# Expert stage: block-list addressing and the waits that precede its DMAs

A Trainium2 kernel in raw Bass, reviewed for correctness before it was run.

## The reference

~~~python
import jax, jax.numpy as jnp
from jax import lax
import numpy as np
D_MODEL = 1024
BATCH = 1
SEQ = 128
DEPTH = 1
DEC_BATCH = 1
DEC_SEQ = 512
PAST_LEN = 128
GRID_W = 64
N_BRANCH = 4
BRANCH_WIDTH = D_MODEL // 4
FT_GROUPS = 4
FT_GROUP = BRANCH_WIDTH // FT_GROUPS
RW_HEAD = 64
RW_HEADS = BRANCH_WIDTH // RW_HEAD
RW_LORA_W = 32
RW_LORA_A = 32
RW_LORA_G = 64
RW_GN_EPS = 64e-5
GLA_HEADS = 4
GLA_DV = BRANCH_WIDTH // GLA_HEADS
GLA_DK = GLA_DV // 2
GLA_KEY_WIDTH = GLA_HEADS * GLA_DK
GLA_RANK = 16
GLA_TAU = 16.0
GLA_CHUNK = 64
CONV_W = 3
N_EXPERTS = 64
EXPERT_FF = 256
SHARED_FF = 256
TOP_K = 8
N_GROUPS = 8
TOPK_GROUPS = 4
ROUTED_SCALE = 2.5
MOE_BLOCK = 128
NORM_EPS = 1e-6
IN_SIZES = (BRANCH_WIDTH,
            BRANCH_WIDTH, BRANCH_WIDTH, BRANCH_WIDTH,
            2 * RW_LORA_W, 2 * RW_LORA_A, RW_LORA_G,
            GLA_KEY_WIDTH, GLA_KEY_WIDTH, BRANCH_WIDTH,
            2 * GLA_RANK, BRANCH_WIDTH,
            BRANCH_WIDTH, BRANCH_WIDTH, BRANCH_WIDTH,
            N_BRANCH * D_MODEL)
IN_WIDTH = sum(IN_SIZES)
kernel_name = 'hybrid_fourier_rwkv7_gla_conv_moe_dit_step'
def rmsnorm(x, g):
    xf = x.astype(jnp.float32)
    y = xf * lax.rsqrt(jnp.mean(xf * xf, axis=-1, keepdims=True) + NORM_EPS)
    return (y * g).astype(x.dtype)
def swiglu(x, w_gate, w_up, w_down):
    return (jax.nn.silu(x @ w_gate) * (x @ w_up)) @ w_down
def ada_modulation(cvec, w_mod, b_mod):
    m = jax.nn.silu(cvec) @ w_mod + b_mod
    return jnp.split(m[:, None, :], 6, axis=-1)
def fourier_mixer(u, grid):
    B, L, _ = u.shape
    uf = u.astype(jnp.float32).reshape(B, L, FT_GROUPS, FT_GROUP)
    if grid:
        rows = L // GRID_W
        y = jnp.fft.fftn(uf.reshape(B, rows, GRID_W, FT_GROUPS, FT_GROUP), axes=(1, 2, 4), norm='ortho').real
    else:
        y = jnp.fft.fftn(uf, axes=(1, 3), norm='ortho').real
    return y.reshape(B, L, BRANCH_WIDTH)
def rwkv7_scan(r, w, k, v, a, b, s0):
    def step(S, xs):
        rt, wt, kt, vt, at, bt = xs
        sa = jnp.einsum('bhvk,bhk->bhv', S, at)
        S = S * wt[:, :, None, :] + sa[..., None] * bt[:, :, None, :] + vt[..., None] * kt[:, :, None, :]
        return S, jnp.einsum('bhvk,bhk->bhv', S, rt)
    xs = tuple(jnp.swapaxes(t, 0, 1) for t in (r, w, k, v, a, b))
    s_final, y = lax.scan(step, s0, xs)
    return jnp.swapaxes(y, 0, 1), s_final
def rwkv7_mixer(r, k, v, w_dn, a_dn, g_dn, p, s0):
    B, L, _ = r.shape
    f32 = jnp.float32
    heads = lambda t: t.reshape(B, L, RW_HEADS, RW_HEAD)
    r, k, v = r.astype(f32), k.astype(f32), v.astype(f32)
    w_dn = w_dn.astype(f32).reshape(B, L, 2, RW_LORA_W)
    a_dn = a_dn.astype(f32).reshape(B, L, 2, RW_LORA_A)
    kk = heads(k * p['rw_k_k'])
    kk = kk / jnp.maximum(jnp.sqrt(jnp.sum(kk * kk, axis=-1, keepdims=True)), 1e-12)
    rh, vh = heads(r), heads(v)
    ys, bonus, finals = [], [], []
    for d in range(2):
        log_w = -jax.nn.softplus(-(p['rw_w0'][d] + jnp.tanh(w_dn[:, :, d]) @ p['rw_w_up'][d])) - 0.5
        decay = heads(jnp.exp(-jnp.exp(log_w)))
        a = jax.nn.sigmoid(p['rw_a0'][d] + a_dn[:, :, d] @ p['rw_a_up'][d])
        kd = heads(k * (1.0 + (a - 1.0) * p['rw_k_a']))
        seq = (rh, decay, kd, vh, -kk, kk * heads(a))
        if d == 1:
            seq = tuple(jnp.flip(t, axis=1) for t in seq)
        y, s_final = rwkv7_scan(*seq, s0[:, d])
        ys.append(jnp.flip(y, axis=1) if d == 1 else y)
        bonus.append(jnp.sum(rh * kd * p['rw_r_k'], axis=-1, keepdims=True) * vh)
        finals.append(s_final)
    y = ys[0] + ys[1]
    mu = jnp.mean(y, axis=-1, keepdims=True)
    var = jnp.mean(jnp.square(y - mu), axis=-1, keepdims=True)
    y = ((y - mu) * lax.rsqrt(var + RW_GN_EPS)).reshape(B, L, BRANCH_WIDTH) * p['rw_ln_w'] + p['rw_ln_b']
    y = y + (bonus[0] + bonus[1]).reshape(B, L, BRANCH_WIDTH)
    g = jax.nn.sigmoid(g_dn.astype(f32)) @ p['rw_g_up']
    return y * g, jnp.stack(finals, axis=1)
def to_chunks(t):
    B, L, H, X = t.shape
    return jnp.transpose(t.reshape(B, L // GLA_CHUNK, GLA_CHUNK, H, X), (1, 0, 3, 2, 4))
def gla_chunked(q, k, v, log_a, s0):
    B, L, H, _ = q.shape
    qc, kc, vc, lc = to_chunks(q), to_chunks(k), to_chunks(v), to_chunks(log_a)
    b = jnp.cumsum(lc, axis=3)
    causal = jnp.tril(jnp.ones((GLA_CHUNK, GLA_CHUNK), dtype=bool))
    rel = jnp.where(causal[:, :, None], b[..., :, None, :] - b[..., None, :, :], -jnp.inf)
    scores = jnp.einsum('nbhik,nbhjk,nbhijk->nbhij', qc, kc, jnp.exp(rel))
    o_intra = jnp.einsum('nbhij,nbhjv->nbhiv', scores, vc)
    b_last = b[..., -1:, :]
    q_dec = qc * jnp.exp(b)
    k_dec = kc * jnp.exp(b_last - b)
    chunk_decay = jnp.exp(b_last[..., 0, :])
    def step(S, xs):
        qd, kd, vv, cd = xs
        o = jnp.einsum('bhik,bhkv->bhiv', qd, S)
        S = S * cd[..., None] + jnp.einsum('bhjk,bhjv->bhkv', kd, vv)
        return S, o
    s_final, o_inter = lax.scan(step, s0, (q_dec, k_dec, vc, chunk_decay))
    o = o_intra + o_inter
    return jnp.transpose(o, (1, 0, 3, 2, 4)).reshape(B, L, H, -1), s_final
def gla_mixer(q, k, v, a_dn, g, p, s0):
    B, L, _ = q.shape
    f32 = jnp.float32
    q = q.astype(f32).reshape(B, L, GLA_HEADS, GLA_DK) * (GLA_DK ** -0.5)
    k = k.astype(f32).reshape(B, L, GLA_HEADS, GLA_DK)
    v = v.astype(f32).reshape(B, L, GLA_HEADS, GLA_DV)
    a_dn = a_dn.astype(f32).reshape(B, L, 2, GLA_RANK)
    outs, finals = [], []
    for d in range(2):
        log_a = jax.nn.log_sigmoid(a_dn[:, :, d] @ p['gla_a_up'][d] + p['gla_a_b'][d]) / GLA_TAU
        seq = (q, k, v, log_a.reshape(B, L, GLA_HEADS, GLA_DK))
        if d == 1:
            seq = tuple(jnp.flip(t, axis=1) for t in seq)
        o, s_final = gla_chunked(*seq, s0[:, d])
        outs.append(jnp.flip(o, axis=1) if d == 1 else o)
        finals.append(s_final)
    o = outs[0] + outs[1]
    o = o * lax.rsqrt(jnp.mean(o * o, axis=-1, keepdims=True) + NORM_EPS)
    o = o.reshape(B, L, BRANCH_WIDTH) * p['gla_norm'] * jax.nn.silu(g.astype(f32))
    return o, jnp.stack(finals, axis=1)
def short_conv_mixer(b, c, x, w):
    z = c * x
    zp = jnp.pad(z, ((0, 0), (1, 1), (0, 0)))
    return b * (w[0] * zp[:, :-2] + w[1] * zp[:, 1:-1] + w[2] * zp[:, 2:])
def token_mixing(h, p, s_rwkv, s_gla, grid):
    B, L, _ = h.shape
    cuts = np.cumsum(IN_SIZES)[:-1].tolist()
    (ft_u, rw_r, rw_k, rw_v, rw_wd, rw_ad, rw_gd,
     gl_q, gl_k, gl_v, gl_ad, gl_g,
     sc_b, sc_c, sc_x, merge_logits) = jnp.split(h @ p['w_in'], cuts, axis=-1)
    y_ft = fourier_mixer(ft_u, grid)
    y_rw, fin_rwkv = rwkv7_mixer(rw_r, rw_k, rw_v, rw_wd, rw_ad, rw_gd, p, s_rwkv)
    y_gl, fin_gla = gla_mixer(gl_q, gl_k, gl_v, gl_ad, gl_g, p, s_gla)
    y_sc = short_conv_mixer(sc_b, sc_c, sc_x, p['conv_w'])
    branches = jnp.stack([t.astype(h.dtype) for t in (y_ft, y_rw, y_gl, y_sc)], axis=2)
    proj = jnp.einsum('blnc,ncd->blnd', branches, p['w_branch'])
    gates = jax.nn.sigmoid(merge_logits.reshape(B, L, N_BRANCH, D_MODEL))
    merged = jnp.sum(gates * proj, axis=2)
    return merged @ p['w_out'], fin_rwkv, fin_gla
def routed_experts(t, idx, gate, wg, wu, wd):
    T, K = idx.shape
    D = t.shape[-1]
    A = T * K
    flat_e = idx.reshape(A)
    order = jnp.argsort(flat_e)
    e_sorted = flat_e[order]
    counts = jnp.bincount(flat_e, length=N_EXPERTS)
    starts = jnp.cumsum(counts) - counts
    padded = (counts + MOE_BLOCK - 1) // MOE_BLOCK * MOE_BLOCK
    pad_end = jnp.cumsum(padded)
    pad_start = pad_end - padded
    slot = pad_start[e_sorted] + (jnp.arange(A) - starts[e_sorted])
    n_blocks = -(-A // MOE_BLOCK) + N_EXPERTS
    P = n_blocks * MOE_BLOCK
    slot_tok = jnp.full((P,), T, jnp.int32).at[slot].set((order // K).astype(jnp.int32))
    slot_gate = jnp.zeros((P,), t.dtype).at[slot].set(gate.reshape(A)[order])
    blk_expert = jnp.minimum(jnp.searchsorted(pad_end, jnp.arange(n_blocks) * MOE_BLOCK, side='right'), N_EXPERTS - 1)
    t_pad = jnp.concatenate([t, jnp.zeros((1, D), t.dtype)], axis=0)
    def block(args):
        tok, g, e = args
        xb = t_pad[tok]
        hb = jax.nn.silu(xb @ wg[e]) * (xb @ wu[e])
        return (hb @ wd[e]) * g[:, None]
    yb = lax.map(block, (slot_tok.reshape(n_blocks, MOE_BLOCK), slot_gate.reshape(n_blocks, MOE_BLOCK), blk_expert))
    out = jnp.zeros((T + 1, D), yb.dtype).at[slot_tok].add(yb.reshape(P, D))
    return out[:T]
def moe_ffn(h, p):
    B, L, D = h.shape
    t = h.reshape(B * L, D)
    T = t.shape[0]
    scores = jax.nn.sigmoid((t @ p['w_router']).astype(jnp.float32))
    sel = scores + p['b_router'].astype(jnp.float32)
    grp_score = jnp.sum(lax.top_k(sel.reshape(T, N_GROUPS, N_EXPERTS // N_GROUPS), 2)[0], axis=-1)
    _, top_g = lax.top_k(grp_score, TOPK_GROUPS)
    gmask = jnp.sum(jax.nn.one_hot(top_g, N_GROUPS, dtype=jnp.float32), axis=1) > 0
    emask = jnp.repeat(gmask, N_EXPERTS // N_GROUPS, axis=-1)
    _, idx = lax.top_k(jnp.where(emask, sel, -jnp.inf), TOP_K)
    w = jnp.take_along_axis(scores, idx, axis=-1)
    w = w / jnp.sum(w, axis=-1, keepdims=True) * ROUTED_SCALE
    routed = routed_experts(t, idx, w.astype(t.dtype), p['we_gate'], p['we_up'], p['we_down'])
    shared = swiglu(t, p['ws_gate'], p['ws_up'], p['ws_down'])
    return (routed + shared).reshape(B, L, D)
def trunk_layer(x, mods, p, s_rwkv, s_gla, grid):
    shift_a, scale_a, gate_a, shift_f, scale_f, gate_f = mods
    h = rmsnorm(x, p['g_norm_mix']) * (1.0 + scale_a) + shift_a
    mix, fin_rwkv, fin_gla = token_mixing(h, p, s_rwkv, s_gla, grid)
    x = x + (gate_a * mix).astype(x.dtype)
    h = rmsnorm(x, p['g_norm_ffn']) * (1.0 + scale_f) + shift_f
    x = x + (gate_f * moe_ffn(h, p)).astype(x.dtype)
    return x, fin_rwkv, fin_gla
def setup_inputs(seed: int = 0) -> dict:
    key = jax.random.key(seed)
    ks = iter(jax.random.split(key, 48))
    nrm = lambda shape, s: jax.random.normal(next(ks), shape, jnp.float32) * s
    D = D_MODEL
    BW = BRANCH_WIDTH
    return {
        'x_prompt': nrm((BATCH, SEQ, D), 1.0),
        'x_sample': nrm((DEC_BATCH, DEC_SEQ, D), 1.0),
        'state_rwkv': nrm((DEC_BATCH, DEPTH, 2, RW_HEADS, RW_HEAD, RW_HEAD), 0.1),
        'state_gla': nrm((DEC_BATCH, DEPTH, 2, GLA_HEADS, GLA_DK, GLA_DV), 0.1),
        'c': nrm((DEC_BATCH, D), 1.0),
        'c_ctx': nrm((D,), 1.0),
        'w_mod': nrm((DEPTH, D, 6 * D), 0.5 * D ** -0.5),
        'b_mod': nrm((DEPTH, 6 * D), 0.02),
        'g_norm_mix': 1.0 + nrm((DEPTH, D), 0.05),
        'g_norm_ffn': 1.0 + nrm((DEPTH, D), 0.05),
        'w_in': nrm((DEPTH, D, IN_WIDTH), D ** -0.5),
        'rw_w0': nrm((DEPTH, 2, BW), 0.5),
        'rw_w_up': nrm((DEPTH, 2, RW_LORA_W, BW), RW_LORA_W ** -0.5),
        'rw_a0': nrm((DEPTH, 2, BW), 0.5),
        'rw_a_up': nrm((DEPTH, 2, RW_LORA_A, BW), RW_LORA_A ** -0.5),
        'rw_g_up': nrm((DEPTH, RW_LORA_G, BW), RW_LORA_G ** -0.5),
        'rw_k_k': 0.85 + nrm((DEPTH, BW), 0.05),
        'rw_k_a': 1.0 + nrm((DEPTH, BW), 0.05),
        'rw_r_k': nrm((DEPTH, RW_HEADS, RW_HEAD), 0.1),
        'rw_ln_w': 1.0 + nrm((DEPTH, BW), 0.05),
        'rw_ln_b': nrm((DEPTH, BW), 0.02),
        'gla_a_up': nrm((DEPTH, 2, GLA_RANK, GLA_KEY_WIDTH), GLA_RANK ** -0.5),
        'gla_a_b': nrm((DEPTH, 2, GLA_KEY_WIDTH), 0.5),
        'gla_norm': 1.0 + nrm((DEPTH, BW), 0.05),
        'conv_w': nrm((DEPTH, CONV_W, BW), 0.5),
        'w_branch': nrm((DEPTH, N_BRANCH, BW, D), BW ** -0.5),
        'w_out': nrm((DEPTH, D, D), D ** -0.5),
        'w_router': nrm((DEPTH, D, N_EXPERTS), D ** -0.5),
        'b_router': nrm((DEPTH, N_EXPERTS), 0.01),
        'we_gate': nrm((DEPTH, N_EXPERTS, D, EXPERT_FF), D ** -0.5),
        'we_up': nrm((DEPTH, N_EXPERTS, D, EXPERT_FF), D ** -0.5),
        'we_down': nrm((DEPTH, N_EXPERTS, EXPERT_FF, D), EXPERT_FF ** -0.5),
        'ws_gate': nrm((DEPTH, D, SHARED_FF), D ** -0.5),
        'ws_up': nrm((DEPTH, D, SHARED_FF), D ** -0.5),
        'ws_down': nrm((DEPTH, SHARED_FF, D), SHARED_FF ** -0.5),
        'g_final': 1.0 + nrm((D,), 0.05),
    }
def reference(x_prompt, x_sample, state_rwkv, state_gla, c, c_ctx,
              w_mod, b_mod, g_norm_mix, g_norm_ffn, w_in,
              rw_w0, rw_w_up, rw_a0, rw_a_up, rw_g_up, rw_k_k, rw_k_a, rw_r_k, rw_ln_w, rw_ln_b,
              gla_a_up, gla_a_b, gla_norm, conv_w, w_branch, w_out,
              w_router, b_router, we_gate, we_up, we_down, ws_gate, ws_up, ws_down, g_final):
    f32 = jnp.float32
    layers = [dict(w_mod=w_mod[l], b_mod=b_mod[l], g_norm_mix=g_norm_mix[l], g_norm_ffn=g_norm_ffn[l],
                   w_in=w_in[l], rw_w0=rw_w0[l], rw_w_up=rw_w_up[l], rw_a0=rw_a0[l], rw_a_up=rw_a_up[l],
                   rw_g_up=rw_g_up[l], rw_k_k=rw_k_k[l], rw_k_a=rw_k_a[l], rw_r_k=rw_r_k[l],
                   rw_ln_w=rw_ln_w[l], rw_ln_b=rw_ln_b[l], gla_a_up=gla_a_up[l], gla_a_b=gla_a_b[l],
                   gla_norm=gla_norm[l], conv_w=conv_w[l], w_branch=w_branch[l], w_out=w_out[l],
                   w_router=w_router[l], b_router=b_router[l], we_gate=we_gate[l], we_up=we_up[l],
                   we_down=we_down[l], ws_gate=ws_gate[l], ws_up=ws_up[l], ws_down=ws_down[l])
              for l in range(DEPTH)]
    B = x_prompt.shape[0]
    zero_rwkv = jnp.zeros((B, 2, RW_HEADS, RW_HEAD, RW_HEAD), f32)
    zero_gla = jnp.zeros((B, 2, GLA_HEADS, GLA_DK, GLA_DV), f32)
    h = x_prompt
    ctx_rwkv, ctx_gla = [], []
    for l in range(DEPTH):
        p = layers[l]
        mods = ada_modulation(c_ctx[None, :], p['w_mod'], p['b_mod'])
        h, fin_rwkv, fin_gla = trunk_layer(h, mods, p, zero_rwkv, zero_gla, False)
        ctx_rwkv.append(fin_rwkv)
        ctx_gla.append(fin_gla)
    y_prompt = rmsnorm(h, g_final)
    new_state_rwkv = jnp.stack(ctx_rwkv, axis=1)
    new_state_gla = jnp.stack(ctx_gla, axis=1)
    z = x_sample
    for l in range(DEPTH):
        p = layers[l]
        mods = ada_modulation(c, p['w_mod'], p['b_mod'])
        z, _, _ = trunk_layer(z, mods, p, state_rwkv[:, l].astype(f32), state_gla[:, l].astype(f32), True)
    y_sample = rmsnorm(z, g_final)
    return (y_prompt, y_sample, new_state_rwkv, new_state_gla)
_drawn_inputs = setup_inputs
def setup_inputs(seed=0):
    import zlib
    import numpy as np
    out = dict(_drawn_inputs(seed))
    spreads = {}
    factors = {'state_rwkv': 33.621,
     'state_gla': 36.167,
     'rw_k_k': 32.534,
     'rw_ln_w': 3.079,
     'rw_ln_b': 14.486,
     'gla_norm': 2.875}
    for name, (base, spread) in spreads.items():
        noise = np.random.default_rng([zlib.crc32(name.encode()), seed]).standard_normal(out[name].shape)
        drawn = base * np.exp(spread * noise) if base else spread * noise
        out[name] = __import__('jax').numpy.asarray(drawn.astype(out[name].dtype))
    for name, factor in factors.items():
        out[name] = (out[name] * factor).astype(out[name].dtype)
    return out
~~~

## The kernel before

This version passed the check below.

Parts that the change does not touch are left out, as marked.

~~~python
from contextlib import ExitStack
import numpy as np
import concourse.bass as bass
from concourse import mybir
F32, U32, I32 = mybir.dt.float32, mybir.dt.uint32, mybir.dt.int32
ALU = mybir.AluOpType
ACT = mybir.ActivationFunctionType
AX = mybir.AxisListType
P = 128
D = 1024
KD = D // P
T_LAT, T_CTX = 512, 128
T = T_LAT + T_CTX
NT = T // P
CTX = NT - 1
BW = 256
NB = 4
EPS = 1e-6
(U_, R_, K_, V_, WA, GDGA, GQ, GK, GV, GG, SB_, SC_, SX) = (0, 2, 4, 6, 8, 9, 10, 11, 12, 14, 16, 18, 20)
N_MIX = 22
GA = 64
(W0, A0, KK, KA, RK, LNW, LNB, GAB, GNORM, CONV) = (0, 4, 8, 10, 12, 14, 16, 18, 20, 22)
N_VEC = 28
LEVELS = (1, 2, 4, 8, 16, 32, 64)
(IDENT, HEADS, LT, GT, LE, GE, LEV_F, LEV_B) = (0, 1, 2, 3, 4, 5, 6, 13)
(ONES, GBLK, C_END) = (20, 21, 23)
class Chain:
    def __init__(self, eng, sem):
        self.eng, self.sem, self.base, self.k = eng, sem, 0, 0
    def link(self, ins):
        ins.then_inc(self.sem, 1)
        self.k += 1
        self.eng.wait_ge(self.sem, self.base + self.k)
    def laps(self, n, per):
        return _Laps(self, n, per)
# ... lines 36 to 54 left out
class Tools:
# ... lines 56 to 64 left out
    def sb(self, name, shape, dt=F32):
        return self.ctx.enter_context(self.nc.sbuf_tensor(name, shape, dt, allow_name_mangling=True))
    def ps(self, name, shape):
        return self.ctx.enter_context(self.nc.psum_tensor(name, shape, F32, allow_name_mangling=True))
    def sem(self, name):
        self.used.append(self.nc.alloc_semaphore(f"{self.stage}_{name}"))
# ... lines 71 to 75 left out
def modulate_and_norm(nc, m):
    RING = 3
    N_COL = 6 * D // 512
    with Tools(nc, "modulate_and_norm") as a:
# ... lines 80 to 104 left out
        with nc.Block() as block:
# ... lines 106 to 140 left out
            def _(dve):
# ... lines 142 to 149 left out
                with dve.Fori(0, N_COL // RING) as i:
                    for b in range(RING):
                        dve.wait_ge(mod_mm[b], i + 1)
                        dve.tensor_add(flat_rows[:, bass.ds((i * RING + b) * 512, 512)], ps_mod[:, b, :],
                                       b_row[:, bass.ds((i * RING + b) * 512, 512)]).then_inc(mod_added[b], 1)
                for b in range(RING):
                    dve.wait_ge(mod_added[b], N_COL // RING)
# ... lines 157 to 455 left out
def rwkv_scan(nc, m, r):
    NL = len(LEVELS) - 1
    H = 4
# ... lines 459 to 461 left out
    with Tools(nc, "rwkv_scan") as a:
# ... lines 463 to 481 left out
        with nc.Block() as block:
# ... lines 483 to 517 left out
            def _(pe):
# ... lines 519 to 521 left out
                def scores(d, bank, half, lhs, rhs, t):
                    for h in range(H):
                        at = half * 256 + (h // 2) * P
                        mm = pe.matmul(ps[d][:, bank + h % 2, at:at + P], head(d, lhs, h, t), head(d, rhs, h, t),
                                       start=True, stop=True)
                    return mm
# ... lines 528 to 532 left out
                for s in range(NT):
                    for d in range(2):
                        t = tile_of[d][s]
                        pe.wait_ge(sc_set[d], s + 1)
                        pe.wait_ge(y_out[d], s)
                        scores(d, 0, 0, r.at, r.bt, t)
                        scores(d, 0, 1, r.bt, r.at, t).then_inc(sc_mm[d], 1)
                        pe.wait_ge(X_upd[d], NL * s)
                        pe.wait_ge(S0_out[d], 1)
                        pe.wait_ge(u_out[d], s)
                        pe.wait_ge(u_set[d], s)
                        scores(d, 2, 0, r.kt, r.at, t)
                        scores(d, 2, 1, r.bt, r.rt, t).then_inc(m_mm[d], 1)
                    for d in range(2):
# ... lines 547 to 572 left out
                    for d in range(2):
                        t = tile_of[d][s]
                        for c in range(2):
                            for h in (2 * c, 2 * c + 1):
                                pe.matmul(ps[d][:, 3, 64 * h:64 * h + 64], MT[d][:, h, :],
                                          r.vtok[:, t, 64 * h:64 * h + 64], start=(h % 2 == 0), stop=False)
                            mm = pe.matmul(pair(d, 3)[:, c, :], r.at[d][:, c, t * P:(t + 1) * P], Sc[d][:, c, :],
                                           start=False, stop=True)
                        mm.then_inc(R_mm[d], 1)
# ... lines 582 to 588 left out
                    for d in range(2):
# ... lines 590 to 599 left out
                        for c in range(2):
                            out = pair(d, 1)[:, c, :]
                            pe.matmul(out, Sc[d][:, c, :], r.rt[d][:, c, t * P:(t + 1) * P], start=True, stop=False)
                            for h in (2 * c, 2 * c + 1):
                                pe.matmul(out, r.vpad[:, t, h, :], QK[d][:, h, :], start=False, stop=False)
                                mm = pe.matmul(out, Upad[d][:, h, :], QB[d][:, h, :], start=False,
                                               stop=(h % 2 == 1))
                        mm.then_inc(y_mm[d], 1)
                for d in range(2):
                    for c in range(2):
# ... lines 610 to 612 left out
            def _(act):
# ... lines 614 to 616 left out
                for s in range(NT):
# ... lines 618 to 629 left out
                    for d in range(2):
                        t = tile_of[d][s]
                        act.wait_ge(y_mm[d], s + 1)
                        act.activation(r.y[d][:, :, t * P:(t + 1) * P], pair(d, 1), ACT.Copy).then_inc(y_out[d], 1)
                for d in range(2):
# ... lines 635 to 637 left out
            def _(dve):
# ... lines 639 to 642 left out
                for s in range(NT):
                    for d in range(2):
# ... lines 645 to 651 left out
                        dve.wait_ge(m_mm[d], s + 1)
                        dve.wait_ge(y_mm[d], s)
                        dve.copy_predicated(split(MT[d][:]), many(cs(strict[d])), bank2(d, 2, 0))
                        dve.copy_predicated(split(QB[d][:]), many(cs(causal[d])), bank2(d, 2, 1)
# ... lines 656 to 673 left out
                    for d in range(2):
                        dve.wait_ge(S_mm[d], s + 1)
                        dve.wait_ge(y_mm[d], s + 1)
                        t = tile_of[d][s]
                        wide = lambda t: r.mid[d][:, :, t:t + 1].to_broadcast([P, 2, P])
# ... lines 679 to 723 left out
def rwkv(nc, m):
    spare = lambda lo, n: m.proj[:, lo:lo + n, :].rearrange("p a t -> p (a t)")
    with Tools(nc, "rwkv") as a:
        two = lambda n, shape: [a.sb(f"{n}{d}", shape) for d in range(2)]
        r = Stage()
        r.rt, r.kt, r.at, r.bt = (two(n, [P, 2, T]) for n in ("rt", "kt", "at", "bt"))
        r.mid = two("mid", [P, 2, NT])
        rwkv_prepare(nc, m, r)
# ... lines 732 to 754 left out
def zero_pads(nc, a, pad):
    cleared = a.sem("pads_cleared")
    with nc.Block() as block:
        @block.gpsimd
# ... lines 759 to 761 left out
def gla_prepare(nc, m, r):
    with Tools(nc, "gla_prepare") as a:
# ... lines 764 to 770 left out
        with nc.Block() as block:
# ... lines 772 to 804 left out
            def _(dve):
# ... lines 806 to 808 left out
                for d in range(2):
# ... lines 810 to 814 left out
                    ch.link(dve.tensor_copy(r.end[d][:], tiles(b[:])[:, :, P - 1]))
                    whole = tiles(b[:])[:, :, P - 1:P].to_broadcast([P, NT, P])
                    if d == 0:
                        ch.link(dve.tensor_copy(r.cum[0][:], b[:]))
                        dve.tensor_sub(tiles(tail[:]), whole, tiles(b[:])).then_inc(cum, 1)
                    else:
                        ch.link(dve.tensor_sub(tail[:], b[:], x[:]))
                        dve.tensor_sub(tiles(r.cum[1][:]), whole, tiles(tail[:])).then_inc(cum, 1)
                    dve.wait_ge(exps, d + 1)
                    dve.tensor_mul(r.qd[d][:], r.q[:], e1[:])
                    dve.tensor_mul(r.kd[d][:], m.proj[:, GK, :], e2[:]).then_inc(prods, 1)
def gla_scores(nc, m, r):
    H = 4
    cs = lambda n: m.const[:, n * P:(n + 1) * P]
    rounds = [(None, d) for d in range(2)] + [(li, d) for li in range(len(LEVELS)) for d in range(2)]
    with Tools(nc, "gla_scores") as a:
# ... lines 831 to 835 left out
        with nc.Block() as block:
# ... lines 837 to 854 left out
            def _(dve):
                def start(n):
# ... lines 857 to 861 left out
                    c = r.cum[d][:].rearrange("p (n w) -> p n w", w=2 * h)
                    at = h - 1 if d == 0 else h
                    dve.tensor_sub(diff[n % 2][:].rearrange("p (n w) -> p n w", w=2 * h), c,
                                   c[:, :, at:at + 1].to_broadcast([P, T // (2 * h), 2 * h])).then_inc(from_mid, 1)
                def copy(n):
                    li, d = rounds[n]
# ... lines 868 to 904 left out
def gla_scan(nc, m, r):
    tile_of = ((CTX, 0, 1, 2, 3), (CTX, 3, 2, 1, 0))
    with Tools(nc, "gla_scan") as a:
# ... lines 908 to 911 left out
        ps_S = [a.ps(f"ps_gS{d}", [P, BW]) for d in range(2)]
        sem2 = lambda n: [a.sem(f"{n}_{d}") for d in range(2)]
        o_mm, S_mm, S_set, o_out, ctx_ok = (sem2(n) for n in ("go_mm", "gS_mm", "gS_set", "go_out", "gctx"))
        zeroed, states_in, states_out, chain = a.sems("gs_zeroed", "gstates_in", "gstates_out", "gs_chain")
# ... lines 916 to 1033 left out
def merge_branches(nc, m):
    with Tools(nc, "merge_branches") as a:
        hT = a.sb("hT_back", [P, KD, T])
        w = a.sb("w_merge_tiles", [P, 2, (KD + 2) * P])
        gate = a.sb("merge_gate", [P, 2, T])
        part = a.sb("merge_part", [P, 2, T])
        acc = a.sb("merge_acc", [P, T])
        ps_l = a.ps("ps_logit", [P, 2, 1024])
        ps_p = a.ps("ps_proj", [P, 2, 1024])
        hT_in, w_in = a.sem("hT_in"), a.ring("wm_in", 2)
        done, gated, multiplied = a.ring("wm_done", 2), a.ring("wm_gate", 2), a.ring("wm_mul", 2)
        chain = a.sem("wm_chain")
        with nc.Block() as block:
            @block.sync
            def _(sp):
                sp.dma_start(hT[:], m.hT_dram).then_inc(hT_in, 16)
                with sp.Fori(0, KD * NB // 2) as i:
                    for b in range(2):
                        sp.wait_ge(done[b], i)
                        sp.dma_start(w[:, b, :], m.w_merge[bass.ds(2 * i + b, 1)].rearrange("a p n -> (a p) n")
                                     ).then_inc(w_in[b], 16)
            @block.tensor
            def _(pe):
                pe.wait_ge(hT_in, 16)
                with pe.Fori(0, KD) as i:
                    for n in range(NB):
                        b, lap = n % 2, 2 * i + n // 2
                        pe.wait_ge(w_in[b], 16 * lap + 16)
                        pe.wait_ge(multiplied[b], lap)
                        for k in range(KD):
                            for lo, hi in ((0, 512), (512, T)):
# ... lines 1065 to 1072 left out
            def _(act):
                with act.Fori(0, KD) as i:
                    for n in range(NB):
                        b, lap = n % 2, 2 * i + n // 2
                        act.wait_ge(done[b], lap + 1)
                        act.wait_ge(multiplied[b], lap)
                        act.activation(gate[:, b, :], ps_l[:, b, 0:T], ACT.Sigmoid).then_inc(gated[b], 1)
            @block.vector
            def _(dve):
                ch = Chain(dve, chain)
                with ch.laps(KD, 4) as i:
                    for n in range(NB):
                        b, lap = n % 2, 2 * i + n // 2
                        dve.wait_ge(gated[b], lap + 1)
                        dve.tensor_mul(part[:, b, :], gate[:, b, :], ps_p[:, b, 0:T]).then_inc(multiplied[b], 1)
                        dve.wait_ge(multiplied[b], lap + 1)
                        if n == 0:
                            ch.link(dve.tensor_copy(acc[:], part[:, b, :]))
                        elif n < NB - 1:
                            ch.link(dve.tensor_add(acc[:], acc[:], part[:, b, :]))
                        else:
                            ch.link(dve.tensor_add(m.merged[:, bass.ds(i, 1), :].rearrange("p a t -> p (a t)"),
                                                   acc[:], part[:, b, :]))
N_EXP, N_GRP, TOP_K, TOP_G, FF = 64, 8, 8, 4, 256
MAX_BLOCKS = N_EXP + T * TOP_K // P
TAB = 3
def group(t):
    return 0 if t == CTX else 1
def output_and_route(nc, m):
    with Tools(nc, "output_and_route") as a:
# ... lines 1103 to 1126 left out
        cnt, nb, end, base, tmp = (a.sb(n, [P, N_EXP]) for n in ("cnt", "nblk", "end", "basee", "tmpe"))
        col = a.sb("col_e", [P, 8])
        tab = a.sb("tab", [P, TAB], I32)
        ps_mix, ps_t, ps_r = a.ps("ps_mix", [P, D]), a.ps("ps_t2", [P, D]), a.ps("ps_r", [P, 512])
        ps_gu, ps_y = a.ps("ps_gu", [P, 2 * FF]), a.ps("ps_y", [P, D])
        (w_in, r_in, mix_mm, mix_out, sq_ok, ms_ok, rms_ok, h2_ok, h2_store, turned, h2T_ok, r_mm, r_out, gu_mm, sig_ok,
         hs_ok, hs_turned, hsT_ok, y_mm, y_out, m_ok, pos_mm, pos_ok, zeroed, list_zero, addr_ok, scattered, cnt_mm,
         tab_ok, tab_store, tab_in, e_chain) = a.sems(*(f"e_{n}" for n in (
            "w_in", "r_in", "mix_mm", "mix_out", "sq_ok", "ms_ok", "rms_ok", "h2_ok", "h2_store", "turned", "h2T_ok", "r_mm",
            "r_out", "gu_mm", "sig_ok", "hs_ok", "hs_turned", "hsT_ok", "y_mm", "y_out", "m_ok", "pos_mm", "pos_ok",
            "zeroed", "list_zero", "addr_ok", "scattered", "cnt_mm", "tab_ok", "tab_store", "tab_in", "chain")))
        iota_e, iota_p = rc[:, 0:N_EXP], rc[:, N_EXP:N_EXP + 1]
        ident, ones, before = (m.const[:, n * P:(n + 1) * P] for n in (IDENT, ONES, LT))
        row = lambda ap, n: ap.unsqueeze(1).to_broadcast([P, n, ap.shape[1]])
        with nc.Block() as block:
# ... lines 1142 to 1168 left out
            def _(pool):
                pool.memset(zero_u[:], 0).then_inc(zeroed, 1)
                pool.wait_ge(zeroed, 1)
                pool.dma_start(m.list_dram.rearrange("(p n) a -> p (n a)", p=P), zero_u[:]).then_inc(list_zero, 16)
                pool.wait_ge(list_zero, 16)
                for t in range(NT):
                    pool.wait_ge(addr_ok, t + 1)
                    for j in range(TOP_K):
                        pool.indirect_dma_start(
                            m.list_dram, bass.IndirectOffsetOnAxis(ap=addr_u[:, t, j:j + 1], axis=0),
                            tok_u[:, t:t + 1], None).then_inc(scattered, 16)
                        pool.wait_ge(scattered, 16 * (t * TOP_K + j + 1))
            @block.tensor
            def _(pe):
# ... lines 1183 to 1195 left out
                def route(t):
# ... lines 1197 to 1203 left out
                    for k in range(KD):
                        mm = pe.matmul(ps_gu[:], h2T[:, t % 2, k, :], w_gu[:, k, :],
                                       start=(k == 0), stop=(k == KD - 1))
                    mm.then_inc(gu_mm, 1)
                def place(t):
                    pe.wait_ge(m_ok, t + 1)
# ... lines 1210 to 1213 left out
                def down(t):
# ... lines 1215 to 1221 left out
                    for n in range(2):
                        for k in range(2):
                            mm = pe.matmul(ps_y[:, n * 512:(n + 1) * 512], hsT[:, t % 2, k * P:(k + 1) * P],
                                           w_dn[:, k, n * 512:(n + 1) * 512], start=(k == 0), stop=(k == 1))
                    mm.then_inc(y_mm, 1)
                pe.wait_ge(w_in, 16 * 9)
                mix(0)
# ... lines 1229 to 1243 left out
            def _(act):
                for t in range(NT + 1):
                    if t < NT:
# ... lines 1247 to 1254 left out
                        act.activation(score[:, t, :], ps_r[:, 0:N_EXP], ACT.Sigmoid).then_inc(r_out, 1)
                        act.wait_ge(gu_mm, t + 1)
                        act.wait_ge(hs_ok, t)
                        act.activation(sg[:], ps_gu[:, 0:FF], ACT.Sigmoid).then_inc(sig_ok, 1)
                    if t >= 1:
                        u = t - 1
                        act.wait_ge(hs_turned, u + 1)
                        act.activation(hsT[:, u % 2, :], ps_t[:, 0:FF], ACT.Copy).then_inc(hsT_ok, 1)
                        act.wait_ge(y_mm, u + 1)
                        act.activation(m.acc[:, u, :], ps_y[:], ACT.Copy).then_inc(y_out, 1)
            @block.vector
            def _(dve):
# ... lines 1267 to 1318 left out
                    ch.link(dve.tensor_reduce(wsum[:], m.weight[:, t, :], AX.X, ALU.add))
                    ch.link(dve.reciprocal(wsum[:], wsum[:]))
                    ch.link(dve.tensor_scalar(m.weight[:, t, :], m.weight[:, t, :], wsum[:], 2.5, ALU.mult, ALU.mult))
                def places(t):
                    dve.wait_ge(pos_mm, t + 1)
                    dve.tensor_copy(pos_in[:], ps_r[:, 128:128 + N_EXP]).then_inc(pos_ok, 1)
                    dve.wait_ge(pos_ok, t + 1)
                    ch.link(dve.tensor_mul(wide[:], eq[:, t], row(pos_in[:], TOP_K)))
                    ch.link(dve.tensor_reduce(pos8[:, t, :], wide[:], AX.X, ALU.add))
                    ch.link(dve.scalar_tensor_tensor(out=addr[:, t, :], in0=idx_e[:, t, :], scalar=float(T),
                                                     in1=pos8[:, t, :], op0=ALU.mult, op1=ALU.add))
                    dve.tensor_copy(addr_u[:, t, :], addr[:, t, :]).then_inc(addr_ok, 1)
                dve.wait_ge(w_in, 16 * 9)
                norm(0)
                dve.wait_ge(r_in, 16 * 6)
                ch.link(dve.tensor_copy(tok_u[:], rc[:, N_EXP + 1:N_EXP + 1 + NT]))
                for t in range(NT):
                    if t + 1 < NT:
                        norm(t + 1)
                    choose(t)
                    silu(t)
                    places(t)
                dve.wait_ge(cnt_mm, 1)
                ch.link(dve.tensor_copy(cnt[:], ps_r[:, 0:N_EXP]))
                ch.link(dve.tensor_scalar(nb[:], cnt[:], 0.0, None, ALU.is_gt))
                for b in range(1, NT):
                    ch.link(dve.scalar_tensor_tensor(out=nb[:], in0=cnt[:], scalar=float(P * b), in1=nb[:],
                                                     op0=ALU.is_gt, op1=ALU.add))
                ch.link(dve.tensor_tensor_scan(end[:], ones[:, 0:N_EXP], nb[:], 0.0, ALU.mult, ALU.add))
                ch.link(dve.tensor_sub(base[:], end[:], nb[:]))
                ch.link(dve.tensor_scalar(tmp[:], end[:], iota_p, None, ALU.is_le))
                ch.link(dve.tensor_reduce(col[:, 0:1], tmp[:], AX.X, ALU.add))
                ch.link(dve.tensor_scalar(col[:, 0:1], col[:, 0:1], float(N_EXP - 1), None, ALU.min))
                ch.link(dve.tensor_scalar(tmp[:], iota_e, col[:, 0:1], None, ALU.is_equal))
                ch.link(dve.tensor_mul(tmp[:], tmp[:], base[:]))
                ch.link(dve.tensor_reduce(col[:, 1:2], tmp[:], AX.X, ALU.add))
                ch.link(dve.tensor_sub(col[:, 1:2], iota_p, col[:, 1:2]))
                ch.link(dve.tensor_scalar(col[:, 1:2], col[:, 1:2], 0.0, float(NT - 1), ALU.max, ALU.min))
                ch.link(dve.tensor_scalar(col[:, 3:4], col[:, 1:2], float(P), None, ALU.mult))
                ch.link(dve.scalar_tensor_tensor(out=col[:, 1:2], in0=col[:, 0:1], scalar=float(T),
                                                 in1=col[:, 3:4], op0=ALU.mult, op1=ALU.add))
                ch.link(dve.tensor_scalar(tmp[:], iota_e, 2.0, end[:, N_EXP - 1:N_EXP], ALU.mult, ALU.is_lt))
                ch.link(dve.tensor_reduce(col[:, 2:3], tmp[:], AX.X, ALU.add))
                ch.link(dve.tensor_copy(m.laps[:], col[:, 2:3]))
                ch.link(dve.tensor_tensor_scan(end[:], ones[:, 0:N_EXP], cnt[:], 0.0, ALU.mult, ALU.add))
                ch.link(dve.tensor_sub(base[:], end[:], cnt[:]))
                ch.link(dve.tensor_scalar(tmp[:], iota_e, col[:, 0:1], None, ALU.is_equal))
                ch.link(dve.tensor_mul(tmp[:], tmp[:], base[:]))
                ch.link(dve.tensor_reduce(col[:, 2:3], tmp[:], AX.X, ALU.add))
                ch.link(dve.scalar_tensor_tensor(out=col[:, 2:3], in0=col[:, 3:4], scalar=1.0, in1=col[:, 2:3],
                                                 op0=ALU.mult, op1=ALU.add))
                dve.tensor_copy(tab[:], col[:, 0:TAB]).then_inc(tab_ok, 1)
                for t in range(NT):
                    ch.link(dve.tensor_mul(wide[:], eq[:, t], row(base[:], TOP_K)))
                    ch.link(dve.tensor_reduce(addr[:, t, :], wide[:], AX.X, ALU.add))
                    ch.link(dve.tensor_add(addr[:, t, :], addr[:, t, :], pos8[:, t, :]))
                ch.link(dve.tensor_copy(m.y_row[:], addr[:]))
def experts(nc, m):
    with Tools(nc, "experts") as a:
        w_gu = a.sb("we_gu", [P, 2, KD, 2 * FF])
        w_dn = a.sb("we_dn", [P, 2, 2, D])
        idx = a.sb("idx_b", [P, 2, 1], U32)
        xg = a.sb("xg", [P, 2, D])
        xT = a.sb("xgT", [P, 2, KD, P])
        sg, hs, hsT = a.sb("sg_b", [P, 2, FF]), a.sb("hs_b", [P, 2, FF]), a.sb("hsT_b", [P, 2, FF])
        y = a.sb("y_b", [P, 2, D])
        ps_x = a.ps("ps_x", [P, 2, D])
        ps_gu = a.ps("ps_gu_b", [P, 2, 2 * FF])
        ps_y = a.ps("ps_y_b", [P, D])
        (gu_in, dn_in, idx_in, gathered, turned, xT_ok, gu_mm, sig_ok, mul_ok, hs_ok, hs_turned, hsT_ok, y_mm, y_ok,
         y_store) = (a.ring(f"b_{n}", 2) for n in (
            "gu_in", "dn_in", "idx_in", "gathered", "turned", "xT_ok", "gu_mm", "sig_ok", "mul_ok", "hs_ok",
            "hs_turned", "hsT_ok", "y_mm", "y_ok", "y_store"))
        laps = lambda eng: eng.value_load(m.laps[0:1, 0:1], min_val=1, max_val=MAX_BLOCKS // 2)
        ident = m.const[:, 0:P]
        def wait_in_loop(eng, sem, value):
            eng.wait_ge(sem, value)
            eng.wait_ge(sem, 0)
        with nc.Block() as block:
            @block.sync
            def _(sp):
                n = laps(sp)
                def entry(blk, c, top):
                    return sp.value_load(m.table[0:1, bass.ds(TAB * blk + c, 1)], min_val=0, max_val=top)
                def load_idx(b, blk, lap):
                    at = entry(blk, 1, N_EXP * T - P)
                    wait_in_loop(sp, gathered[b], 16 * lap)
                    sp.dma_start(idx[:, b, :], m.list_dram[bass.ds(at, P), :]).then_inc(idx_in[b], 16)
                for b in range(2):
                    load_idx(b, b, 0)
                with sp.Fori(0, n) as i:
                    for b in range(2):
                        e = entry(2 * i + b, 0, N_EXP - 1)
                        w = lambda ap: ap[0][bass.ds(e, 1)]
                        wait_in_loop(sp, gu_mm[b], i)
                        sp.dma_start(w_gu[:, b, :, 0:FF], w(m.we_gate).rearrange("a (p k) n -> p (a k) n", k=KD)
                                     ).then_inc(gu_in[b], 16)
                        sp.dma_start(w_gu[:, b, :, FF:], w(m.we_up).rearrange("a (p k) n -> p (a k) n", k=KD)
                                     ).then_inc(gu_in[b], 16)
                        wait_in_loop(sp, y_mm[b], i)
                        sp.dma_start(w_dn[:, b], w(m.we_down).rearrange("a (k p) n -> p (a k) n", p=P)
                                     ).then_inc(dn_in[b], 16)
                        load_idx(b, 2 * i + 2 + b, i + 1)
            @block.gpsimd
            def _(pool):
                n = laps(pool)
                def gather(b, lap):
                    wait_in_loop(pool, idx_in[b], 16 * lap + 16)
                    pool.indirect_dma_start(xg[:, b, :], None, m.h2_dram,
                                            bass.IndirectOffsetOnAxis(ap=idx[:, b, :], axis=0)
                                            ).then_inc(gathered[b], 16)
                for b in range(2):
                    gather(b, 0)
                with pool.Fori(0, n) as i:
                    for b in range(2):
                        pool.wait_ge(turned[b], i + 1)
                        gather(b, i + 1)
                    for b in range(2):
                        at = pool.value_load(m.table[0:1, bass.ds(TAB * (2 * i + b) + 2, 1)], min_val=0,
                                             max_val=T * TOP_K + T - P)
                        pool.wait_ge(y_store[1 - b], 16 * (i + b))
                        wait_in_loop(pool, y_ok[b], i + 1)
                        pool.dma_start(m.y_dram[bass.ds(at, P), :], y[:, b, :]).then_inc(y_store[b], 16)
                for b in range(2):
                    pool.wait_ge(gathered[b], 16 * n + 16)
                    wait_in_loop(pool, y_store[b], 16 * n)
                pool.memset(m.stores_done[:], 0.0)
            @block.tensor
            def _(pe):
                n = laps(pe)
                with pe.Fori(0, n) as i:
                    for b in range(2):
                        pe.wait_ge(gathered[b], 16 * i + 16)
                        pe.wait_ge(hsT_ok[b], i)
                        for k in range(KD):
                            mm = pe.transpose(ps_x[:, b, k * P:(k + 1) * P], xg[:, b, k::KD], ident)
                        mm.then_inc(turned[b], 1)
                    for b in range(2):
                        pe.wait_ge(xT_ok[b], i + 1)
                        pe.wait_ge(gu_in[b], 32 * i + 32)
                        pe.wait_ge(hs_ok[b], i)
                        for k in range(KD):
                            mm = pe.matmul(ps_gu[:, b, :], xT[:, b, k, :], w_gu[:, b, k, :],
                                           start=(k == 0), stop=(k == KD - 1))
                        mm.then_inc(gu_mm[b], 1)
                    for b in range(2):
                        pe.wait_ge(hs_ok[b], i + 1)
                        for k in range(2):
                            mm = pe.transpose(ps_x[:, b, k * P:(k + 1) * P], hs[:, b, k * P:(k + 1) * P], ident)
                        mm.then_inc(hs_turned[b], 1)
                        pe.wait_ge(hsT_ok[b], i + 1)
                        pe.wait_ge(dn_in[b], 16 * i + 16)
                        pe.wait_ge(y_ok[1 - b], i + b)
                        for c in range(2):
                            for k in range(2):
                                mm = pe.matmul(ps_y[:, c * 512:(c + 1) * 512], hsT[:, b, k * P:(k + 1) * P],
                                               w_dn[:, b, k, c * 512:(c + 1) * 512], start=(k == 0), stop=(k == 1))
                        mm.then_inc(y_mm[b], 1)
            @block.scalar
            def _(act):
                n = laps(act)
                with act.Fori(0, n) as i:
                    for b in range(2):
                        act.wait_ge(turned[b], i + 1)
                        act.activation(xT[:, b].rearrange("p k t -> p (k t)"), ps_x[:, b, :], ACT.Copy
                                       ).then_inc(xT_ok[b], 1)
                    for b in range(2):
                        act.wait_ge(gu_mm[b], i + 1)
                        act.activation(sg[:, b, :], ps_gu[:, b, 0:FF], ACT.Sigmoid).then_inc(sig_ok[b], 1)
                    for b in range(2):
# ... lines 1489 to 1491 left out
            def _(dve):
                n = laps(dve)
                with dve.Fori(0, n) as i:
# ... lines 1495 to 1499 left out
                    for b in range(2):
                        dve.wait_ge(y_mm[b], i + 1)
                        dve.wait_ge(y_store[b], 16 * i)
                        dve.tensor_copy(y[:, b, :], ps_y[:]).then_inc(y_ok[b], 1)
def combine(nc, m):
    RING = 6
    with Tools(nc, "combine") as a:
# ... lines 1507 to 1514 left out
        with nc.Block() as block:
# ... lines 1516 to 1528 left out
            def _(pool):
                for n in range(NT * TOP_K):
# ... lines 1531 to 1533 left out
                    pool.indirect_dma_start(rows[:, n % RING, :], None, m.y_dram[0:T * TOP_K, :],
                                            bass.IndirectOffsetOnAxis(ap=m.y_row[:, t, j:j + 1], axis=0)
                                            ).then_inc(got[n % RING], 16)
            @block.scalar
# ... lines 1538 to 1541 left out
                    act.wait_ge(ms_ok, t + 1)
                    act.activation(rms[:, t:t + 1], ss[:, t:t + 1], ACT.Sqrt).then_inc(rms_ok, 1)
            @block.vector
            def _(dve):
                ch = Chain(dve, chain)
                dve.wait_ge(vec_in, 48)
                for t in range(NT):
                    acc = m.acc[:, t, :]
                    for j in range(TOP_K):
                        n = t * TOP_K + j
                        dve.wait_ge(got[n % RING], 16 * (n // RING + 1))
                        dve.scalar_tensor_tensor(out=acc, in0=rows[:, n % RING, :], scalar=m.weight[:, t, j:j + 1],
                                                 in1=acc, op0=ALU.mult, op1=ALU.add).then_inc(used, 1)
                        dve.wait_ge(used, n + 1)
                    ch.link(dve.tensor_mul(acc, acc, gate[:, group(t), :]))
                    dve.tensor_add(m.x[:, t, :], m.x[:, t, :], acc).then_inc(x_ok, 1)
                    dve.wait_ge(sq_ok, t + 1)
                    dve.tensor_scalar(ss[:, t:t + 1], ss[:, t:t + 1], 1.0 / D, EPS, ALU.mult, ALU.add
                                      ).then_inc(ms_ok, 1)
                    dve.wait_ge(rms_ok, t + 1)
                    ch.link(dve.reciprocal(rms[:, t:t + 1], rms[:, t:t + 1]))
                    if t >= 2:
                        dve.wait_ge(out_store, 16 * (t - 1))
                    dve.scalar_tensor_tensor(out=out[:, t % 2, :], in0=m.x[:, t, :], scalar=rms[:, t:t + 1],
                                             in1=gf[:], op0=ALU.mult, op1=ALU.mult).then_inc(out_ok, 1)
def trunk_kernel(nc, **dram):
    m = Stage()
    for name, ap in dram.items():
        m.__dict__[name] = ap
    scratch = lambda name, shape, dt=F32: nc.dram_tensor(name, shape, dt, kind="Internal").ap()
    m.mod_dram = scratch("mod_dram", [2, 6, D])
    m.hT_dram = scratch("hT_dram", [P, KD, T])
    m.h2_dram = scratch("h2_dram", [T, D])
    m.list_dram = scratch("list_dram", [N_EXP * T, 1], U32)
    m.tab_dram = scratch("tab_dram", [P, TAB], I32)
    m.y_dram = scratch("y_dram", [T * TOP_K + T, D])
    with Tools(nc, "trunk_kernel") as whole:
        m.const = whole.sb("const", [P, C_END * P])
        m.vec = whole.sb("vec", [P, N_VEC])
        m.stores_done = whole.sb("stores_done", [P, 1])
        with ExitStack() as branch_life:
            with Tools(nc, "trunk_kernel") as a:
                m.hT = a.sb("hT", [P, KD, T])
                modulate_and_norm(nc, m)
                m.proj = branch_life.enter_context(nc.sbuf_tensor("proj", [P, N_MIX, T], F32, side="right"))
                project_in(nc, m)
            m.branch = branch_life.enter_context(nc.sbuf_tensor("branch", [P, 2 * NB, T], F32, side="right"))
            fourier_and_conv(nc, m)
            rwkv(nc, m)
            gla(nc, m)
            m.merged = whole.sb("merged", [P, KD, T])
            merge_branches(nc, m)
        m.x = whole.sb("x", [P, NT, D])
        m.acc = whole.sb("acc", [P, NT, D])
        m.weight = whole.sb("weight", [P, NT, TOP_K])
        m.y_row = whole.sb("y_row", [P, NT, TOP_K], U32)
        m.laps = whole.sb("laps", [P, 1], I32)
        m.table = whole.sb("table", [1, TAB * P], I32)
        output_and_route(nc, m)
        experts(nc, m)
        combine(nc, m)
def constants():
    i, j = np.meshgrid(np.arange(P), np.arange(P), indexing="ij")
    blocks = [i == j, i // 64 == j // 64, i < j, i > j, i <= j, i >= j]
    for h in LEVELS:
        blocks.append((i // (2 * h) == j // (2 * h)) & (i % (2 * h) < h) & (j % (2 * h) >= h))
    for h in LEVELS:
        blocks.append((i // (2 * h) == j // (2 * h)) & (i % (2 * h) >= h) & (j % (2 * h) < h))
    blocks.append(i >= 0)
    for half in range(2):
        blocks.append(i // 32 == (j + P * half) // 64)
    out = np.concatenate([b.astype(np.float32) for b in blocks], axis=1)
    assert out.shape[1] == C_END * P
    return out
def fourier_constants():
    k = np.arange(64)
    one = np.exp(-2j * np.pi * np.outer(k, k) / 64)
    ch = np.kron(np.eye(2), one)
    channel = np.concatenate([ch.real, -ch.imag], axis=1)
# ... lines 1621 to 1626 left out
def pack_inputs(v):
# ... lines 1628 to 1635 left out
    merge = np.concatenate([merge, branch], axis=3).reshape(KD * NB, P, (KD + 2) * P)
    col = lambda a: a.reshape(-1, P).T
    vectors = np.concatenate([col(v[n][0]) for n in (
        "rw_w0", "rw_a0", "rw_k_k", "rw_k_a", "rw_r_k", "rw_ln_w", "rw_ln_b", "gla_a_b", "gla_norm", "conv_w")], axis=1)
    cond = np.stack([v["c_ctx"].reshape(P, KD), v["c"].reshape(P, KD)], axis=2)
# ... lines 1641 to 1647 left out
_INS = ["x_prompt", "x_sample", "state_rwkv", "state_gla", "w_mod", "b_mod", "g_norm_mix", "g_norm_ffn",
        "rw_g_up", "gla_a_up", "w_out", "w_router", "b_router", "we_gate", "we_up", "we_down",
        "ws_gate", "ws_up", "ws_down", "g_final"]
_OUTS = [("y_prompt", (1, T_CTX, D)), ("y_sample", (1, T_LAT, D)), ("new_rwkv", (1, 1, 2, 4, 64, 64)),
         ("new_gla", (1, 1, 2, 4, 32, 64))]
def kernel(**inputs):
# ... lines 1654 to 1662 left out
    dram = {name: nc.dram_tensor(name, a.shape, mybir.dt.from_np(a.dtype), kind="ExternalInput").ap()
            for name, a in arrays.items()}
    for name, shape in _OUTS:
        dram[name] = nc.dram_tensor(name, shape, F32, kind="ExternalOutput").ap()
# ... lines 1667 to 1670 left out
~~~

## The change

The stage that runs the routed experts should load each block's token list through a view indexed by expert and by 128-row part, so the table carries the part number and one vector operation on the address goes away. The paired waits that ended in a wait for zero are replaced by single waits. On GpSimd, a small add into a scratch column now carries the wait for the token list, and the indirect gather follows it in program order. The closing memset is dropped, and the waits for the last gathers and stores remain.

~~~diff
--- before.py
+++ after.py
@@ -1354,10 +1354,8 @@
                 ch.link(dve.tensor_reduce(col[:, 1:2], tmp[:], AX.X, ALU.add))
                 ch.link(dve.tensor_sub(col[:, 1:2], iota_p, col[:, 1:2]))
                 ch.link(dve.tensor_scalar(col[:, 1:2], col[:, 1:2], 0.0, float(NT - 1), ALU.max, ALU.min))
                 ch.link(dve.tensor_scalar(col[:, 3:4], col[:, 1:2], float(P), None, ALU.mult))
-                ch.link(dve.scalar_tensor_tensor(out=col[:, 1:2], in0=col[:, 0:1], scalar=float(T),
-                                                 in1=col[:, 3:4], op0=ALU.mult, op1=ALU.add))
                 ch.link(dve.tensor_scalar(tmp[:], iota_e, 2.0, end[:, N_EXP - 1:N_EXP], ALU.mult, ALU.is_lt))
                 ch.link(dve.tensor_reduce(col[:, 2:3], tmp[:], AX.X, ALU.add))
                 ch.link(dve.tensor_copy(m.laps[:], col[:, 2:3]))
                 ch.link(dve.tensor_tensor_scan(end[:], ones[:, 0:N_EXP], cnt[:], 0.0, ALU.mult, ALU.add))
@@ -1390,41 +1388,44 @@
             "gu_in", "dn_in", "idx_in", "gathered", "turned", "xT_ok", "gu_mm", "sig_ok", "mul_ok", "hs_ok",
             "hs_turned", "hsT_ok", "y_mm", "y_ok", "y_store"))
         laps = lambda eng: eng.value_load(m.laps[0:1, 0:1], min_val=1, max_val=MAX_BLOCKS // 2)
         ident = m.const[:, 0:P]
-        def wait_in_loop(eng, sem, value):
-            eng.wait_ge(sem, value)
-            eng.wait_ge(sem, 0)
+        lists = m.list_dram.rearrange("(e b p) c -> e b p c", e=N_EXP, p=P)
+        tick, tick_set = a.sb("tick", [P, 1]), a.sem("tick_set")
         with nc.Block() as block:
             @block.sync
             def _(sp):
                 n = laps(sp)
                 def entry(blk, c, top):
                     return sp.value_load(m.table[0:1, bass.ds(TAB * blk + c, 1)], min_val=0, max_val=top)
                 def load_idx(b, blk, lap):
-                    at = entry(blk, 1, N_EXP * T - P)
-                    wait_in_loop(sp, gathered[b], 16 * lap)
-                    sp.dma_start(idx[:, b, :], m.list_dram[bass.ds(at, P), :]).then_inc(idx_in[b], 16)
+                    e, part = entry(blk, 0, N_EXP - 1), entry(blk, 1, NT - 1)
+                    sp.wait_ge(gathered[b], 16 * lap)
+                    sp.dma_start(idx[:, b, :], lists[bass.ds(e, 1), bass.ds(part, 1)].rearrange("a b p c -> (a b p) c")
+                                 ).then_inc(idx_in[b], 16)
                 for b in range(2):
                     load_idx(b, b, 0)
                 with sp.Fori(0, n) as i:
                     for b in range(2):
                         e = entry(2 * i + b, 0, N_EXP - 1)
                         w = lambda ap: ap[0][bass.ds(e, 1)]
-                        wait_in_loop(sp, gu_mm[b], i)
+                        sp.wait_ge(gu_mm[b], i)
                         sp.dma_start(w_gu[:, b, :, 0:FF], w(m.we_gate).rearrange("a (p k) n -> p (a k) n", k=KD)
                                      ).then_inc(gu_in[b], 16)
                         sp.dma_start(w_gu[:, b, :, FF:], w(m.we_up).rearrange("a (p k) n -> p (a k) n", k=KD)
                                      ).then_inc(gu_in[b], 16)
-                        wait_in_loop(sp, y_mm[b], i)
+                        sp.wait_ge(y_mm[b], i)
                         sp.dma_start(w_dn[:, b], w(m.we_down).rearrange("a (k p) n -> p (a k) n", p=P)
                                      ).then_inc(dn_in[b], 16)
                         load_idx(b, 2 * i + 2 + b, i + 1)
             @block.gpsimd
             def _(pool):
+                pool.memset(m.zero[:], 0.0).then_inc(tick_set, 1)
                 n = laps(pool)
                 def gather(b, lap):
-                    wait_in_loop(pool, idx_in[b], 16 * lap + 16)
+                    pool.wait_ge(tick_set, 1 + 2 * lap + b)
+                    pool.wait_ge(idx_in[b], 16 * lap + 16)
+                    pool.tensor_add(tick[:], m.zero[:], m.zero[:]).then_inc(tick_set, 1)
                     pool.indirect_dma_start(xg[:, b, :], None, m.h2_dram,
                                             bass.IndirectOffsetOnAxis(ap=idx[:, b, :], axis=0)
                                             ).then_inc(gathered[b], 16)
                 for b in range(2):
@@ -1436,14 +1437,13 @@
                     for b in range(2):
                         at = pool.value_load(m.table[0:1, bass.ds(TAB * (2 * i + b) + 2, 1)], min_val=0,
                                              max_val=T * TOP_K + T - P)
                         pool.wait_ge(y_store[1 - b], 16 * (i + b))
-                        wait_in_loop(pool, y_ok[b], i + 1)
+                        pool.wait_ge(y_ok[b], i + 1)
                         pool.dma_start(m.y_dram[bass.ds(at, P), :], y[:, b, :]).then_inc(y_store[b], 16)
                 for b in range(2):
                     pool.wait_ge(gathered[b], 16 * n + 16)
-                    wait_in_loop(pool, y_store[b], 16 * n)
-                pool.memset(m.stores_done[:], 0.0)
+                    pool.wait_ge(y_store[b], 16 * n)
             @block.tensor
             def _(pe):
                 n = laps(pe)
                 with pe.Fori(0, n) as i:
@@ -1577,9 +1577,9 @@
     m.y_dram = scratch("y_dram", [T * TOP_K + T, D])
     with Tools(nc, "trunk_kernel") as whole:
         m.const = whole.sb("const", [P, C_END * P])
         m.vec = whole.sb("vec", [P, N_VEC])
-        m.stores_done = whole.sb("stores_done", [P, 1])
+        m.zero = whole.sb("zero", [P, 1])
         with ExitStack() as branch_life:
             with Tools(nc, "trunk_kernel") as a:
                 m.hT = a.sb("hT", [P, KD, T])
                 modulate_and_norm(nc, m)
~~~

## The check

The check is the build for the chip, then a run in the instruction-level simulator with its race detector on. The run must end, and the outputs must be finite and agree with the reference within bounds. The ways it can end:

A. it passes
B. a data race: two accesses to the same memory (SBUF, PSUM or DRAM) that nothing orders, a PSUM bank conflict among them
C. a semaphore race: a wait that different increments can meet, or an increment or clear that is not ordered with a wait and can change what the wait sees
D. deadlock or hang: instructions wait on each other for ever, whether the build finds the cycle, the simulator stops, or the run times out
E. NaN or inf turns up in an output or on the way
F. wrong values: finite, but they differ from the reference by more than the check allows
G. a read of memory that was never written or still holds another tile's data, or an access out of bounds
H. the build refuses the kernel: no space, an operand or instruction that the hardware rules do not allow, or a check of the builder such as low-precision accumulation
I. the chip stops the program with an error

## The review, before the run

**Table and index arithmetic.** `col[:, 1:2]` now stops at `clamp(iota_p - base, 0, NT - 1)`, an integer from 0 to 4. `col[:, 3:4]` still holds part × 128, and the y-row computation reads that column and not `col[:, 1:2]`, so the removed operation had no other visible reader.

`lists` splits 40960 rows into e = 64, b = 5, p = 128, with strides 640, 128 and 1. Picking (e, part) gives offset e·640 + part·128, which is the old `at`. The largest is 63·640 + 4·128 = 40832, and 128 rows from there end exactly at 40960. The bounds given to `entry` are 63 and 4, and both columns are clamped to them. The result `[1,1,128,1]` merges to `[128,1]`, matching `idx[:, b, :]`.

**Look-ahead blocks.** `load_idx(b, 2 * i + 2 + b, i + 1)` reaches block 2n + 1. With n ≤ 52 that is 105, inside the 128 table rows. Blocks past the end still give clamped values.

**`idx` buffer.** SP writes it after `sp.wait_ge(gathered[b], 16 * lap)`, so the previous gather from that slot has landed. The gather follows `pool.wait_ge(idx_in[b], 16 * lap + 16)`. One load per slot is in flight, so no two DMAs share a count.

**`xg` buffer.** `pool.wait_ge(turned[b], i + 1)` still precedes the gather for lap i + 1, and PE raises `turned` after its transposes have read the slot.

**`tick_set`.** The memset gives 1. gather(0,0) waits for 1 and leaves 2. gather(1,0) waits for 2 and leaves 3. In trip i, gather(0,i+1) waits for 3 + 2i and gather(1,i+1) for 4 + 2i, each adding one. Every wait equals the number of increments already issued, so there is neither a stall nor an ambiguity. It also orders the memset of `m.zero` before the add's reads, and each write of `tick` before the next.

**Order between the add and the gather.** This deserves the least trust. The indirect DMA may no longer have a wait of its own directly in front: `idx_in` and `turned` come before `tensor_add`, and the gather only follows that add on the Pool queue. The add's result is not read by the gather, so its completion is irrelevant. What matters is that the queue cannot pass the add's wait. The Trainium skill's page "GPSIMD Engine Reference" has SWDGE descriptors produced by Q7 cores, behind the same broadcast queue as other Pool instructions, so a gather behind a blocked add should stay behind it. A detector that separated sequencer from engine here would report a race on `idx` or `xg`.

**Weights.** `sp.wait_ge(gu_mm[b], i)` and `sp.wait_ge(y_mm[b], i)` have the same thresholds as before; the dropped `wait_ge(sem, 0)` ordered nothing. A register-valued wait directly before a dynamically addressed SP DMA already exists in `merge_branches`, with `sp.wait_ge(done[b], i)`.

**Stores to `y_dram`.** `y_store[1 - b]` at 16·(i + b) still serialises the overlapping 128-row stores. `pool.wait_ge(y_ok[b], i + 1)` still orders the read of `y`. This is a register wait in front of a Pool DMA with a register address, a form not visible elsewhere in the shown code, so a builder rule could object.

**End of the block.** The waits for `gathered[b]` at 16n + 16 and `y_store[b]` at 16n match n + 1 gathers and n stores per slot. Nothing needs the removed memset's data. The only doubt is a register wait as the last Pool instruction of a block, and the block's end should keep program order.

**Uninitialised reads and space.** `m.zero` is written before the first add, and `tick` is never read. The added SBUF is one four-byte column. Both operands of the GpSimd add are in SBUF.

**Registers.** SP gains one table load per `load_idx`, four in all, which is a small increase.

**Numerics.** All table values are small integers, exact in fp32. No model arithmetic changed.

Chances: A 0.66, B 0.12, C 0.04, D 0.03, E 0.01, F 0.03, G 0.02, H 0.08, I 0.01.

Forecast: A

## The result

The version passed the check.

## An earlier try

An earlier version of this change failed with a data race:

~~~text
RaceCondition: Single-core race (core 0)
WRITE(tick_6233) without proper synchronization with prior op WRITE(tick_6233) which is Pool instruction #167, but this WRITE is only synchronized with Pool instructions through #166.
Prior Instruction I-6463 :  PL TensorTensor wait:S[experts_b_idx_in0]>=16 out=[dt.float32@tick_6233_set:[[1, 128], [1, 1]]] in=[dt.float32@zero_51_set:[[1, 128], [1, 1]], dt.float32@zero_51_set:[[1, 128], [1, 1]]] op=AluOpType.add 
Current Instruction I-6468 :  PL TensorTensor wait:S[experts_b_idx_in1]>=16 out=[dt.float32@tick_6233_set:[[1, 128], [1, 1]]] in=[dt.float32@zero_51_set:[[1, 128], [1, 1]], dt.float32@zero_51_set:[[1, 128], [1, 1]]] op=AluOpType.add 
~~~

From that version to this one:

~~~diff
--- before.py
+++ after.py
@@ -1414,23 +1414,23 @@
                         sp.dma_start(w_gu[:, b, :, FF:], w(m.we_up).rearrange("a (p k) n -> p (a k) n", k=KD)
                                      ).then_inc(gu_in[b], 16)
                         sp.wait_ge(y_mm[b], i)
                         sp.dma_start(w_dn[:, b], w(m.we_down).rearrange("a (k p) n -> p (a k) n", p=P)
                                      ).then_inc(dn_in[b], 16)
                         load_idx(b, 2 * i + 2 + b, i + 1)
             @block.gpsimd
             def _(pool):
                 pool.memset(m.zero[:], 0.0).then_inc(tick_set, 1)
-                pool.wait_ge(tick_set, 1)
                 n = laps(pool)
                 def gather(b, lap):
+                    pool.wait_ge(tick_set, 1 + 2 * lap + b)
                     pool.wait_ge(idx_in[b], 16 * lap + 16)
-                    pool.tensor_add(tick[:], m.zero[:], m.zero[:])
+                    pool.tensor_add(tick[:], m.zero[:], m.zero[:]).then_inc(tick_set, 1)
                     pool.indirect_dma_start(xg[:, b, :], None, m.h2_dram,
                                             bass.IndirectOffsetOnAxis(ap=idx[:, b, :], axis=0)
                                             ).then_inc(gathered[b], 16)
                 for b in range(2):
                     gather(b, 0)
                 with pool.Fori(0, n) as i:
                     for b in range(2):
                         pool.wait_ge(turned[b], i + 1)
                         gather(b, i + 1)
~~~

## Why

**The scratch column decides.** In the earlier try, `tick` was written by a Pool add that raised no semaphore. The detector named two such writes. Their waits are `S[experts_b_idx_in0]>=16` and `S[experts_b_idx_in1]>=16`, and 16 is the lap-0 threshold of `16 * lap + 16`. They are therefore the adds of `gather(0, 0)` and `gather(1, 0)`.

Between the two adds the code of the earlier try waits only for `idx_in[1]`. That semaphore is raised by an SP load whose own guard, `sp.wait_ge(gathered[b], 16 * lap)`, is a wait for 0 at lap 0. Nothing on that path depends on the first add, and the detector did not take Pool program order as a substitute.

The passing version adds `.then_inc(tick_set, 1)` to the add and puts `pool.wait_ge(tick_set, 1 + 2 * lap + b)` before it. The memset makes 1. The two prologue gathers wait for 1 and 2 and leave 3. In trip i the waits are 3 + 2i and 4 + 2i, and the trip leaves 5 + 2i, which is the next trip's first wait.

Each wait is met exactly when every earlier add and the memset have completed. The memset of `m.zero` is thereby ordered before its readers as well. A threshold one too low would leave two writes unordered again; one too high would make Pool wait for an increment that lies behind the wait. Neither was run.

**The gather behind the add.** `idx[:, b, :]` is written by SP's load and read by the gather. The wait on `idx_in[b]` now stands before `tensor_add`, and the gather follows on the same queue. In the earlier try the tool prints that wait as part of the add itself. The pass shows that the detector accepts the gather as ordered behind it.

The same holds for `turned[b]`, which protects `xg`. It is raised after PE's transposes have read the slot.

**Other buffers.** The old list is not overwritten before its gather has landed, because of `sp.wait_ge(gathered[b], 16 * lap)`. For the weights, `sp.wait_ge(gu_mm[b], i)` and `sp.wait_ge(y_mm[b], i)` keep their old thresholds, and the removed wait for 0 could always be met.

**Addresses.** `lists` has strides 640, 128 and 1, so (e, part) gives e·640 + part·128, the sum that the removed vector operation produced. Part is clamped to 0..4 and e to 63, so the last list ends at 63·640 + 4·128 + 128 = 40960, the length of `list_dram`. Had the flat load kept reading column 1, it would have started at row 0 to 4 for every expert. That was not run.

**The end of the block.** `y_store[b]` is waited for at 16n after n stores per slot, and `gathered[b]` at 16n + 16 after n + 1 gathers. `combine` then reads `y_dram`. In the last trip `pool.wait_ge(y_store[1 - b], 16 * (i + b))` already waits for slot 0's last store, so dropping the closing store waits would leave slot 1's last store without a wait in the shown Pool code; not run. The removed memset touched only its own column, and the pass shows that the check accepts the waits without it.

**What is not settled.** The kernel before had no add, but there a wait for 0 stood between the `idx_in` wait and the gather. No run shown leaves out both, so whether the gather could carry the `idx_in` wait itself is unknown. Nothing printed shows which of its two waits the add carries in this version. The earlier try prints one report only, so whether adds of later laps also lacked an order there is open.

## On a chip

The pass leaves open whether, on a chip, descriptor generation for the gather always stays behind a wait held by the add in front of it; no hardware measurement of that pair is shown. The Trainium skill's page "TensorE: Matmul & The Clock Gate" calls GPSIMD strict FIFO per Q7 core, which supports it, while the GPSIMD page cited in the review says that consecutive Pool instructions are no barrier between different cores.

## The review in hindsight

The review chose A, and A was the result. The step that decided it is the `tick_set` count: "Every wait equals the number of increments already issued", together with "each write of `tick` before the next". That is precisely the order whose absence made the earlier try fail, so the count closed the one race known to have existed here.

The review put its least trust in the gather behind the add and left 0.12 on a data race. The pass closes that doubt for the detector, and the earlier report adds a supporting fact by printing the `idx_in` wait on the add itself. The review's reason for dismissing the add's completion is sound: the gather does not read `tick`. It could have said more sharply that the add's completion matters to the next add, because both write the same column. It did count that order, so this is a matter of emphasis and not an error.

## What to carry to other kernels

When a small instruction is added only to carry a wait, treat its output as a real buffer: two writes of the same scratch column on one Pool queue were reported as a race until each add raised a semaphore and the next waited for it. Count that chain through the prologue and every trip, and check that each wait equals the increments issued before it in code order. When an address sum moves from data into a view, recompute the strides and the last row, and look for every other reader of the changed table column.
